# A change to a kernel

A Trainium2 kernel in raw Bass. Each change is traced through the code before it is run; then its result is given, and at the end why.

## The inputs

From the reference program:

~~~python
D_MODEL = 1024
BATCH = 1
SEQ = 256
DEPTH = 2
N_MEM = 256
HEAD_DIM = 64
ROPE_THETA = 500000.0
ROPE_FRACTION = 4
RMS_EPS = 1e-6
NEG_INF = -1e30
TINY = 1e-20
DSA_HEADS = 8
DSA_IDX_HEADS = 8
DSA_IDX_DIM = 32
DSA_TOPK = 256
DSA_QBLOCK = 128
MOBA_HEADS = 8
MOBA_BLOCK = 256
MOBA_TOPK = 3
MOBA_QBLOCK = 32
NSA_HEADS = 16
NSA_GROUPS = 4
NSA_CMP_LEN = 32
NSA_CMP_STRIDE = 16
NSA_SEL_LEN = 64
NSA_SEL_TOPK = 16
NSA_WINDOW = 512
NSA_QBLOCK = 32
NSA_FORCE = 1e4
MEM_HEADS = 4
MEM_HEAD_DIM = 128
D_FF = ((8 * D_MODEL + 3 * 256 - 1) // (3 * 256)) * 256
AB_SIZES = (DSA_HEADS * HEAD_DIM, HEAD_DIM, HEAD_DIM, DSA_IDX_HEADS * DSA_IDX_DIM, DSA_IDX_DIM, DSA_IDX_HEADS, MOBA_HEADS * HEAD_DIM, MOBA_HEADS * HEAD_DIM, MOBA_HEADS * HEAD_DIM)
AB_WIDTH = sum(AB_SIZES)
AB_MIX_WIDTH = (DSA_HEADS + MOBA_HEADS) * HEAD_DIM
C_SIZES = (NSA_HEADS * HEAD_DIM,) + (NSA_GROUPS * HEAD_DIM,) * 6 + (NSA_HEADS * 3,)
C_WIDTH = sum(C_SIZES)
C_MIX_WIDTH = NSA_HEADS * HEAD_DIM
def setup_inputs(seed=0):
    out = dict(first_inputs(seed))
    for name, value in second_inputs(seed + 1).items():
        if name != "x":
            out[name + "_2"] = value
    return out
def setup_inputs(seed=0):
    import zlib
    import numpy as np
    out = dict(_drawn_inputs(seed))
    spreads = {}
    factors = {'norm_mem': 8.0,
     'norm_mem_src': 8.0,
     'dsa_q_norm': 8.0,
     'dsa_k_norm': 8.0,
     'moba_q_norm': 8.0,
     'moba_k_norm': 6.549,
     'nsa_q_norm': 8.0,
     'nsa_kcmp_norm': 8.0,
     'nsa_ksel_norm': 8.0,
     'nsa_kwin_norm': 8.0,
     'nsa_cmp_pos_k': 8.0,
     'mem_q_norm': 8.0,
     'mem_k_norm': 8.0,
     'norm1_g_2': 3.481,
     'pool_scale_2': 8.0,
     'conv_b_2': 14.545,
     'rg_b_r_2': 44.74,
     'rg_b_i_2': 64.0,
     'norm2_g_2': 12.571,
     'router_group_b_2': 28.091,
     'router_expert_b_2': 44.747,
     'norm_f_g_2': 8.164}
    for name, (base, spread) in spreads.items():
        noise = np.random.default_rng([zlib.crc32(name.encode()), seed]).standard_normal(out[name].shape)
        drawn = base * np.exp(spread * noise) if base else spread * noise
        out[name] = jnp.asarray(drawn.astype(out[name].dtype))
    for name, factor in factors.items():
        out[name] = (out[name] * factor).astype(out[name].dtype)
    return out
~~~

## The kernel

This version passes the check below. Parts that the changes do not touch are left out, as marked.

~~~python
from contextlib import ExitStack
import math
import numpy as np
import concourse.bass as bass
from concourse import mybir
F32 = mybir.dt.float32
F32R = mybir.dt.float32r
I32 = mybir.dt.int32
ALU = mybir.AluOpType
ACT = mybir.ActivationFunctionType
AX = mybir.AxisListType.X
P = 128
T = 256
C = T // P
D = 1024
KC = D // P
# ... lines 17 to 19 left out
RING = 3
UNIT = 2048
# ... lines 22 to 38 left out
AQ, AK, AV, IQ, IK, IW, BQ, BK, BV, AB_W = 0, 512, 576, 640, 896, 928, 936, 1448, 1960, 2472
NQ, KCMP, VCMP, KSEL, VSEL, KWIN, VWIN, GT, C_W = 0, 1024, 1280, 1536, 1792, 2048, 2304, 2560, 2608
# ... lines 41 to 53 left out
        self.w, self.c0, self.width, self.k, self.evac = w, c0, width, k, evac
        self.unit, self.units, self.index = unit, -(-k // 4), index
        self.end = unit + self.units
        self.done_act, self.done_dve = done_act, done_dve
        self.order = range(self.units)
class Plan:
    def __init__(self):
        self.slabs, self.loads, self.width, self.dmas = [], [], [], []
        self.act = self.dve = 0
        self.turns, self.turn_act, self.turn_dve = 0, [0], [0]
        self.turn_in_scores = set()
        self.items = self.outs = self.emptied = 0
    def product(self, w, width, k=KC, evac="both", first=0):
        out = []
        for c0 in range(first, first + width, 512):
            n = min(512, first + width - c0)
            self.act += evac == "both"
            self.dve += 1 if evac == "both" else 2
            s = Slab(w, c0, n, k, evac, len(self.width), len(self.slabs), self.act, self.dve)
            self.slabs.append(s)
            self.loads.append(s)
            self.width += [min(4, k) * n] * s.units
            self.dmas += [1] * s.units
            out.append(s)
        return out
# ... lines 79 to 106 left out
        run = Run(n, per, self.item(n), self.outs, batch, self.emptied, tiles)
# ... lines 108 to 110 left out
    def landed(self, u):
        e = self.experts_
        if u >= e.base:
            slot = e.raw_slot(u)
# ... lines 115 to 124 left out
        self.base, self.end = base, base + 6 * N_RUN
# ... lines 126 to 134 left out
        self.prob, self.masked, self.probt = tiles
        self.n, self.per, self.first, self.outs, self.batch, self.banks = n, per, first, outs, batch, banks
# ... lines 137 to 140 left out
    def __init__(self, branches, scale, weight=None, first=None):
        self.branches, self.scale, self.weight, self.first = branches, scale, weight, first
        self.at = (0, branches[0].nk)
        self.width = branches[0].nk + branches[1].nk
def build(nc, a, out):
    ctx = ExitStack()
    with ctx:
# ... lines 148 to 152 left out
        def flag(name):
            if name not in flags:
                flags[name] = sem(name)
            return flags[name]
        raw = [sb(f"raw{i}", [P, UNIT]) for i in range(RING)]
        whi = [sb(f"whi{i}", [P, UNIT], F32R) for i in range(RING)]
        wlo = [sb(f"wlo{i}", [P, UNIT], F32R) for i in range(RING)]
        x = sb("x", [P, C, D])
        ahi, alo = sb("ahi", [P, KC, T], F32R), sb("alo", [P, KC, T], F32R)
# ... lines 162 to 164 left out
        memo = sb("memo", [P, 4096])
# ... lines 166 to 181 left out
        item_min, item_sum, item_inv = (sb(n, [P, 64]) for n in ("item_min", "item_sum", "item_inv"))
# ... lines 183 to 185 left out
        q_sum, q_y, q_t, q_u = (sb(n, [P, 2 * C])[:, :] for n in ("q_sum", "q_y", "q_t", "q_u"))
# ... lines 187 to 200 left out
        psum = [ctx.enter_context(nc.psum_tensor(f"bank{i}", [P, 512], F32)) for i in range(8)]
        G, TB, SCB = psum[0:4], psum[4:6], psum[6:8]
# ... lines 203 to 205 left out
        def zv(off, width):
            return z[:, off:off + C * width].rearrange("p (c n) -> p c n", c=C)
        def heads(view, first, n, d):
            return view[:, :, first:first + n * d].rearrange("p c (h d) -> p c h d", d=d)
        raw_loaded = [sem(f"raw_loaded{i}") for i in range(RING_E)]
        hi_done, lo_done, unit_used = (sem(n) for n in ("hi_done", "lo_done", "unit_used"))
        slab_act, slab_dve = sem("slab_emptied_act"), sem("slab_emptied_dve")
        turned, turn_act, turn_dve = sem("turned"), sem("turn_emptied_act"), sem("turn_emptied_dve")
        scored, item_masked, exped = sem("scored"), sem("item_masked"), sem("exped")
        item_weighed, prob_scaled, pved = sem("item_weighed"), sem("prob_scaled"), sem("pved")
        heads_hi, heads_lo = sem("heads_hi"), sem("heads_lo")
# ... lines 217 to 223 left out
        plan = Plan()
        L = [{}, {}]
        M = [{}, {}]
# ... lines 227 to 283 left out
        E = plan.experts()
# ... lines 285 to 290 left out
        Z0, Z1, ZM = zv(0, AB_W), zv(0, C_W), zv(0, 512)
# ... lines 292 to 364 left out
        def bank_of(s, c):
            return G[2 * (s.index % 2) + c][:, 0:s.width]
# ... lines 367 to 436 left out
        def items_mem(l):
            return [Item([Branch(feat[:, T * h + P * c:T * h + P * (c + 1)], memk[l][:, h, :], T, zero[:, :],
                                 [memv[l][:, b, P * h:P * h + P] for b in range(C)],
                                 G[h // 2][:, T * (h % 2) + P * c:T * (h % 2) + P * c + P]) for c in range(C)], P ** -0.5)
                    for h in range(4)]
# ... lines 442 to 444 left out
        def xsrc(c, k):
# ... lines 446 to 453 left out
        def _(sp):
# ... lines 455 to 457 left out
            def load_expert(u, src):
                slot, m = E.raw_slot(u), u - E.base
# ... lines 460 to 572 left out
        def _(pool):
# ... lines 574 to 591 left out
            def mem_q_scales(l):
                by_token = lambda v: v.rearrange("p (c h) -> p c h", c=C)
                pool.wait_ge(flag("heads_squared"), HEADS_SQUARED.index(f"memq{l}b") + 1)
# ... lines 595 to 604 left out
            def scale_probs(items, run, first=0):
                for t, it in enumerate(items):
                    if t < first:
                        continue
                    p_ = run.prob[(run.first + t) % 4]
                    pool.wait_ge(item_weighed, run.outs + t + 1)
                    for n in range(2):
                        nk = it.branches[n].nk
                        pn = p_[:, it.at[n]:it.at[n] + nk]
                        inv = item_inv[:, 2 * t + n:2 * t + n + 1]
                        if it.weight is None:
                            ins = pool.tensor_tensor(pn, pn, inv.broadcast_to([P, nk]), ALU.mult)
                        else:
                            ins = pool.tensor_scalar(pn, pn, inv, it.weight[:, n:n + 1], ALU.mult, ALU.mult)
                    ins.then_inc(prob_scaled, 1)
# ... lines 620 to 631 left out
            def norm_heads(v, first, gs):
                n = v.shape[2]
                r = s_y[:, first:first + C * n].rearrange("p (c h) -> p c h", c=C).unsqueeze(3).broadcast_to([P, C, n, DH])
                step(pool.tensor_tensor(v, v, r, ALU.mult))
                for u_, g in gs:
                    m = u_.shape[2]
                    ins = pool.tensor_tensor(u_, u_, gains[:, g, :].unsqueeze(1).unsqueeze(1).broadcast_to([P, C, m, DH]), ALU.mult)
                step(ins)
                return rope(v, ROPET)
            va, vq, vk = heads(Z0, AQ, 9, DH), heads(Z0, BQ, 8, DH), heads(Z0, BK, 8, DH)
            pool.wait_ge(flag("gains_in"), 16 * 8)
            pool.wait_ge(flag("rotation"), 1)
            pool.wait_ge(slab_act, L[0]["in"][1].done_act)
            pool.wait_ge(slab_dve, L[0]["in"][1].done_dve)
            step(rope(heads(Z0, IQ, 9, 32), ROPET, 4))
# ... lines 647 to 649 left out
            step(norm_heads(va, 0, [(va[:, :, 0:8, :], N_AQ), (va[:, :, 8:9, :], N_AK)]))
            for n in range(2):
                ins = pool.tensor_copy(COPIES[:, :, P + DH * n:P + DH * n + DH], Z0[:, :, AK:AV])
            ins.then_inc(flag("qk_ready0"), 1)
            for n, v, first, g in ((1, vq, 20, N_BQ), (2, vk, 36, N_BK)):
                pool.wait_ge(flag("head_scales"), n + 1)
                norm_heads(v, first, [(v, g)]).then_inc(flag("qk_ready0"), 1)
# ... lines 657 to 663 stand in the diff
            pool.memset(POST_GROUP, 0.0).then_inc(flag("cmp_cleared"), 1)
            pool.wait_ge(flag("keys_normed"), 1)
            keys_ = ((heads(Z1, KSEL, 4, DH), N_KS), (heads(Z1, KWIN, 4, DH), N_KW))
            for v, g in keys_:
                ins = pool.tensor_tensor(v, v, gains[:, g, :].unsqueeze(1).unsqueeze(1).broadcast_to([P, C, 4, DH]), ALU.mult)
            step(ins)
            step(rope(keys_[0][0], ROPET1))
            rope(keys_[1][0], ROPET1).then_inc(flag("keys_roped"), 1)
            pool.wait_ge(flag("keys_roped"), 1)
            for n, last in ((0, L[1]["q0turn"] + 2), (1, L[1]["q1turn2"] + 1)):
                pool.wait_ge(flag("q_plain1"), n + 1)
                pool.wait_ge(turned, last)
                rope(heads(Z1, NQ + 512 * n, 8, DH), ROPET1).then_inc(flag("q_roped1"), 1)
# ... lines 677 to 683 stand in the diff
            pool.wait_ge(turn_act, plan.turn_act[N["uturn"] + 6])
            for g, w in enumerate(POOL_WINDOWS):
                p_, src, span = POOLT[:, g, :], UPT[:, g, :], 1
                cur = src
                while span < w:
                    nxt = pool_sum[0] if cur is not pool_sum[0] else pool_sum[1]
# ... lines 690 to 693 left out
                step(pool.tensor_tensor(p_[:, w - 1:T], cur[:, w - 1:T], numbers[:, w - 1:w].broadcast_to([P, T - w + 1]), ALU.mult))
# ... lines 695 to 701 left out
            pool.wait_ge(slab_dve, N["out"][0].done_dve)
# ... lines 703 to 749 left out
        def _(act):
# ... lines 751 to 757 left out
            def split_to(end):
                while at[0] < min(end, E.base):
                    u = at[0]
                    hi(u, u % RING, plan.width[u], plan.landed(u))
                    at[0] += 1
            def expert_hi(u):
                slot = plan.raw_slot(u)
                act.wait_ge(raw_loaded[slot], plan.landed(u))
                act.wait_ge(unit_used, u - RING + 1)
                act.activation(whi[u % RING][:, :], RAW[slot], ACT.Copy).then_inc(hi_done, 1)
            def product(slabs, dst, src=bank_of, scale=True, ahead=2):
                for s in slabs:
                    split_to(s.end + ahead)
                    if s.evac == "both":
                        act.wait_ge(unit_used, s.end)
                        act.activation(dst(s, 0), src(s, 0), ACT.Copy, scale=row_scale[:, 0:1] if scale is True else scale
                                       ).then_inc(slab_act, 1)
            def to_t(base, batches, gain, dst):
                for b in batches:
                    act.wait_ge(turned, base + b + 1)
                    bank = turn_bank(base + b)
                    for n in range(2):
                        k = 2 * b + n
                        ins = act.activation(dst[:, k, :], bank[:, T * n:T * n + T], ACT.Copy,
                                             scale=gain(k) if callable(gain) else gain)
                    ins.then_inc(turn_act, 1)
            def squares(src, tag, scratch=2048, first=0):
                for c in range(C):
                    ins = act.activation(z[:, scratch + D * c:scratch + D * c + D], src[:, c, :], ACT.Square,
                                         accum_out=sumsq[:, first + c:first + c + 1])
                ins.then_inc(flag("rows_squared"), 1)
            def head_squares(parts, slabs, tag):
                act.wait_ge(slab_act, slabs[-1].done_act)
                act.wait_ge(slab_dve, slabs[-1].done_dve)
                for src, dst in parts:
                    ins = act.activation(dst, src, ACT.Square)
                ins.then_inc(flag("heads_squared"), 1)
            def turn_copy(n, dst):
                act.wait_ge(turned, n + 1)
                act.activation(dst, turn_bank(n)[:, 0:dst.shape[1]], ACT.Copy).then_inc(turn_act, 1)
            def attention(items, run, banks, apart=False, between=None):
                n, per = run.n, run.per
                def exp_item(i):
                    it, g = items[i], run.first + i
                    act.wait_ge(item_masked, g + 1)
                    if i >= 4:
                        act.wait_ge(turned, run.batch + i - 3)
                    for m in range(2):
                        a_, b_ = it.at[m], it.at[m] + it.branches[m].nk
                        ins = act.activation(run.prob[g % 4][:, a_:b_], run.masked[g % 2][:, a_:b_], ACT.Exp, scale=-1.0,
                                             bias=item_min[:, 2 * i + m:2 * i + m + 1],
                                             accum_out=item_sum[:, 2 * i + m:2 * i + m + 1])
                    ins.then_inc(exped, 1)
                for t in range(0, n + 8, 2):
                    if t >= 8 and (t - 6) % per == 0:
                        k = banks[(t - 6) // per - 1]
                        act.wait_ge(pved, run.outs + t - 6)
                        act.activation(ahi[:, bank_chunks(k, apart), :], G[k][:, :].rearrange("p (k t) -> p k t", k=2),
                                       ACT.Copy).then_inc(heads_hi, 1)
                    if t < n:
                        exp_item(t)
                    if 0 <= t - 4 < n:
                        i = t - 3
                        act.wait_ge(turned, run.batch + i + 1)
                        if i >= 2:
                            act.wait_ge(pved, run.outs + i - 1)
                        w = items[i].width
                        act.activation(run.probt[1][:, 0:w], TB[(run.batch + i) % 2][:, 0:w], ACT.Copy).then_inc(turn_act, 1)
                    if t < n:
# ... lines 827 to 836 stand in the diff
                        for m in range(2):
                            ins = act.activation(run.prob[t][:, T * m:T * m + T], SCB[g % 2][:, T * m:T * m + T], ACT.Exp,
                                                 scale=mem_q_scale[:, m, t:t + 1], bias=mem_bias[:, t, m:m + 1],
                                                 accum_out=item_sum[:, 2 * t + m:2 * t + m + 1])
                        ins.then_inc(exped, 1)
                    i = t - 3
                    if 0 <= i < 4 and i % 2:
                        act.wait_ge(turned, run.batch + i + 1)
                        if i >= 2:
                            act.wait_ge(pved, run.outs + i - 1)
                        act.activation(run.probt[1], TB[(run.batch + i) % 2][:, :], ACT.Copy).then_inc(turn_act, 1)
                    if t >= 5 and t % 2:
                        k = banks[(t - 5) // 2]
                        act.wait_ge(pved, run.outs + t - 3)
                        act.activation(ahi[:, 2 * k:2 * k + 2, :], G[k][:, :].rearrange("p (k t) -> p k t", k=2),
                                       ACT.Copy).then_inc(heads_hi, 1)
            def ff_up_out(b, j, static=True):
                for c in range(C):
                    if c == 0:
                        act.wait_ge(unit_used, ff_gu_unit(j))
                        if not static or ff_n(j) >= 1:
                            act.wait_ge(ff_silu, ff_n(j))
                    act.activation(silu[:, c, 0, :], up_bank(b, j, c)[:, 0:FB], ACT.Tanh, scale=half_scale[:, c:c + 1]).then_inc(ff_tanh, 1)
            def ff_hidden(j, dst=FHI):
                act.wait_ge(ff_turned, ff_n(j) + 1)
                act.activation(dst, SCB[0][:, :].rearrange("p (f t) -> p f t", f=2), ACT.Copy).then_inc(ff_hi, 1)
# ... lines 863 to 887 left out
            def group_rows(g, banks=range(2)):
                for b in banks:
                    act.wait_ge(gathered, 2 * g + b + 1)
                    act.activation(rows_of(bhi, g)[:, 4 * b:4 * b + 4, :], y_bank(g, b)[:, :].rearrange("p (k s) -> p k s", k=4),
                                   ACT.Copy).then_inc(rows_hi, 1)
            def slot_weights(g):
                act.wait_ge(weights_gathered, g + 1)
                act.activation(SLOT_W[g % 2], SCB[1][:, 0:5], ACT.Copy).then_inc(weights_out, 1)
            def picks(g):
                act.wait_ge(picks_turned, g + 1)
                act.activation(PICK_T, SCB[1][:, 256:512], ACT.Copy).then_inc(picks_out, 1)
# ... lines 899 to 958 left out
            for l in range(2):
# ... lines 960 to 966 left out
                if l == 0:
# ... lines 968 to 1010 left out
                    def first_out(t):
# ... lines 1012 to 1014 left out
                else:
# ... lines 1016 to 1024 left out
                    act.activation(HIT, HID, ACT.Tanh, scale=0.5).then_inc(flag("cmp_tanh"), 1)
# ... lines 1026 to 1040 left out
                    product(s["vg"], z1_dst, z1_src, ahead=0)
                    act.wait_ge(slab_act, s["vg"][-1].done_act)
                    act.wait_ge(slab_dve, s["vg"][-1].done_dve)
                    act.activation(GATE, Z1[:, :, GT:C_W], ACT.Tanh, scale=0.5).then_inc(flag("gates_tanh"), 1)
# ... lines 1045 to 1058 left out
                    attention(items1(), s["heads"], (2, 3, 0, 1), True, between=compressed)
                act.wait_ge(slab_dve, M[l]["kv"][-1].done_dve)
                act.activation(zv(4944, 512), memk_rows[l], ACT.Square).then_inc(flag("heads_squared"), 1)
                product(s["out"][0:1], None)
                to_t(s["mturn"], range(2), gain_of(G_MEM[l]), bhi)
                product(s["out"][1:2], None)
                split_to(s["mq"][0].end + 1)
                to_t(s["mturn"], range(2, 4), gain_of(G_MEM[l]), bhi)
# ... lines 1067 to 1090 stand in the diff
                product(s["mo"][1:2], None)
                to_t(s["fturn"], range(2, 4), gain_of(G_FFN[l]), bhi)
                act.wait_ge(slab_dve, s["mo"][-1].done_dve)
                squares(x, f"ffn{l}")
                split_to(at[0] + 1)
                act.wait_ge(flag("rows_scaled"), ROWS_SCALED.index(f"ffn{l}") + 1)
                blocks(s["ff"])
                split_to(s["ff"].base + 3 * s["ff"].n + 2)
            to_t(N["hturn"], range(4), gain_of(G_N1), ahi)
# ... lines 1100 to 1102 left out
            act.wait_ge(flag("rows_scaled"), ROWS_SCALED.index("mix2") + 1)
            for n in range(5):
                product(N["in"][n:n + 1], lambda s_, c: ZA[:, n, c, :])
# ... lines 1106 to 1111 left out
            product(N["gates"][0:1], lambda s_, c: ZG[:, c, s_.c0 - GA:s_.c0 - GA + 512])
            for k in range(8):
                if k == 2:
                    for n in range(2):
                        act.wait_ge(flag("gelu_inner"), n + 1)
                        ins = act.activation(GELU[n], GELU[n], ACT.Tanh, scale=math.sqrt(2 / math.pi))
                    ins.then_inc(flag("gelu_tanh"), 1)
                act.wait_ge(turned, N["gturn"] + k + 1)
# ... lines 1120 to 1123 left out
                act.activation(IG[:, k, :], bank[:, T:2 * T], ACT.Tanh, scale=0.5, bias=HB[:, 1, k:k + 1]).then_inc(turn_act, 1)
# ... lines 1125 to 1127 left out
            act.activation(ULT, RG, ACT.Exp, scale=-1.0).then_inc(flag("decay"), 1)
# ... lines 1129 to 1131 left out
            act.wait_ge(slab_act, N["gates"][1].done_act)
            act.wait_ge(slab_dve, N["gates"][1].done_dve)
            act.activation(ZG[:, :, 0:D], ZG[:, :, 0:D], ACT.Tanh, scale=0.5).then_inc(flag("mix_gates"), 1)
# ... lines 1135 to 1137 left out
            act.activation(RG, RG, ACT.Sqrt, scale=0.25).then_inc(flag("drive_scale"), 1)
# ... lines 1139 to 1141 left out
            def lru_hi(n):
                act.wait_ge(flag("lru_out"), n + 1)
                act.activation(ahi[:, 4 * n:4 * n + 4, :], ULT[:, 4 * n:4 * n + 4, :], ACT.Copy).then_inc(flag("lru_hi"), 1)
            lru_hi(0)
            act.wait_ge(slab_act, N["gates"][3].done_act)
            act.wait_ge(slab_dve, N["gates"][3].done_dve)
            act.activation(ZG[:, :, D:2 * D], ZG[:, :, D:2 * D], ACT.Tanh, scale=0.5).then_inc(flag("mix_gates"), 1)
# ... lines 1149 to 1189 left out
        def _(dve):
# ... lines 1191 to 1196 left out
            def split_to(end):
                while at[0] < min(end, E.base):
                    lo(at[0], at[0] % RING, plan.width[at[0]])
                    at[0] += 1
            def half_lo(part):
                u = at[0]
                half = slice(UNIT // 2 * part, UNIT // 2 * part + UNIT // 2)
                if part == 0:
                    dve.wait_ge(hi_done, u + 1)
                ins = dve.tensor_tensor(wlo[u % RING][:, half], raw[u % RING][:, half], whi[u % RING][:, half].bitcast(F32), ALU.subtract)
                if part:
                    ins.then_inc(lo_done, 1)
                    at[0] += 1
            def expert_lo_half(u, part):
                slot, half = u % RING, slice(UNIT // 2 * part, UNIT // 2 * part + UNIT // 2)
# ... lines 1212 to 1219 left out
            def product(slabs, dst, src=bank_of, scale=True, ahead=2):
                for s in slabs:
                    split_to(s.end + ahead)
                    dve.wait_ge(unit_used, s.end)
                    if s.evac == "both":
                        if scale is None:
                            dve.tensor_copy(dst(s, 1), src(s, 1)).then_inc(slab_dve, 1)
                        else:
                            dve.tensor_scalar(dst(s, 1), src(s, 1), (row_scale if scale is True else scale)[:, 1:2], None,
                                              ALU.mult).then_inc(slab_dve, 1)
                    else:
                        for c in range(C):
                            if dst is None:
                                xs = x[:, c, s.c0:s.c0 + s.width]
                                dve.tensor_tensor(xs, xs, bank_of(s, c), ALU.add).then_inc(slab_dve, 1)
                            else:
                                dst(s, c)
                if slabs[-1].evac == "dve":
                    dve.wait_ge(slab_dve, slabs[-1].done_dve)
# ... lines 1239 to 1314 left out
            def head_scales(sq, n, tag, first, more=0):
                dve.wait_ge(flag("heads_squared"), HEADS_SQUARED.index(tag) + 1)
# ... lines 1317 to 1319 left out
            def attention(items, run, banks, apart=False, between=None, ahead=None):
                n, per = run.n, run.per
                def mask_item(i):
# ... lines 1323 to 1326 left out
                    for m, b_ in enumerate(it.branches):
                        s_ = slice(it.at[m], it.at[m] + b_.nk)
# ... lines 1329 to 1331 left out
                def weigh_item(i):
                    inv = item_inv[:, 2 * i:2 * i + 2]
                    dve.wait_ge(exped, run.first + i + 1)
                    dve.reciprocal(inv, item_sum[:, 2 * i:2 * i + 2]).then_inc(item_weighed, 1)
                for t in range(0, n + 10, 2):
                    if t < n:
                        mask_item(t)
                    if t >= 10 and (t - 8) % per == 0:
                        bank_ = (t - 8) // per
                        k = banks[bank_ - 1]
                        dve.wait_ge(heads_hi, run.banks + bank_)
                        dve.tensor_tensor(alo[:, bank_chunks(k, apart), :], G[k][:, :].rearrange("p (k t) -> p k t", k=2),
                                          ahi[:, bank_chunks(k, apart), :].bitcast(F32), ALU.subtract).then_inc(heads_lo, 1)
                    if t < n:
                        mask_item(t + 1)
                    if ahead:
                        ahead(t)
                    if 0 <= t - 4 < n:
                        i = t - 4
                        dve.wait_ge(turned, run.batch + i + 1)
                        if i >= 2:
                            dve.wait_ge(pved, run.outs + i - 1)
                        w = items[i].width
                        dve.tensor_copy(run.probt[0][:, 0:w], TB[(run.batch + i) % 2][:, 0:w]).then_inc(turn_dve, 1)
# ... lines 1356 to 1362 left out
                        between(t)
                        between(t + 1)
            def mem_q_norm(l, n):
                dve.wait_ge(flag("heads_squared"), HEADS_SQUARED.index(f"memq{l}") + 1)
                ss = s_mean[:, 0:2 * C].rearrange("p (c h) -> p c h", c=C)
                step(dve.tensor_reduce(ss, heads(zv(2048, 512), 256 * n, 2, P), AX, ALU.add))
                step(dve.tensor_tensor(ss, ss, half_scale2[:, :].unsqueeze(2).broadcast_to([P, C, 2]), ALU.mult))
# ... lines 1370 to 1381 stand in the diff
                        dve.wait_ge(scored, g + 1)
# ... lines 1383 to 1388 stand in the diff
                    if t == 0:
                        dve.wait_ge(turned, second_turn + 1)
# ... lines 1391 to 1400 stand in the diff
                    if 0 <= i < 4 and i % 2 == 0:
                        dve.wait_ge(turned, run.batch + i + 1)
# ... lines 1403 to 1410 stand in the diff
                        dve.tensor_tensor(alo[:, 2 * k:2 * k + 2, :], G[k][:, :].rearrange("p (k t) -> p k t", k=2),
                                          ahi[:, 2 * k:2 * k + 2, :].bitcast(F32), ALU.subtract).then_inc(heads_lo, 1)
            def ff_silu_(b, j, static=True):
                n = b.start + j
                for c in range(C):
                    dve.wait_ge(ff_tanh, 2 * n + c + 1)
                    if c == 0 and (not static or n >= 1):
# ... lines 1418 to 1449 left out
            def add_blocks(b, l, base, gain):
                for n in range(2):
                    split_to(b.base + 3 * b.n + 1)
                    dve.wait_ge(unit_used, b.base + 3 * b.n) if n else dve.wait_ge(flag(f"ff_summed{l}"), 1)
# ... lines 1454 to 1575 left out
            for l in range(2):
# ... lines 1577 to 1582 left out
                if l == 0:
# ... lines 1584 to 1646 left out
                    def ahead(t):
# ... lines 1648 to 1650 left out
                else:
# ... lines 1652 to 1724 left out
                    def second_turn(t):
                        if t == 4:
                            turns(s["cmpturn2"], 1, lambda b: CPT[1])
                    attention(items1(), s["heads"], (2, 3, 0, 1), True, between=compressed, ahead=second_turn)
                product(s["out"][0:1], None)
                mk = heads(memk_rows[l], 0, 4, P)
# ... lines 1731 to 1733 left out
                head_norm([(heads(zv(4944, 512), 0, 4, P), mk, [(mk, mem_k_gain[:, l, :])])], P, f"mk{l}")
# ... lines 1735 to 1737 left out
                split_to(s["mq"][0].end + 1)
                to_t(s["mturn"], range(2, 4), gain_of(G_MEM[l]), bhi, blo)
                split_to(s["mq"][0].end + 2)
                row_scales(f"memq{l}")
                zm = lambda s_, c: ZM[:, c, s_.c0:s_.c0 + 256]
                product(s["mq"][0:1], zm, scale=None)
                mem_q_norm(l, 0)
# ... lines 1745 to 1751 stand in the diff
                product(s["mo"][1:2], None, ahead=1)
                split_to(s["mo"][1].end + 2)
                to_t(s["fturn"], range(2, 4), gain_of(G_FFN[l]), bhi, blo)
                row_scales(f"ffn{l}")
                blocks(s["ff"])
                add_blocks(s["ff"], l, *((N["hturn"], gain_of(G_N1)) if l else (L[1]["hturn"], gain_of(G_MIX[1]))))
            row_scales("mix2")
            def decay_rates():
# ... lines 1760 to 1776 left out
                for n, r in enumerate((R_BR, R_BI)):
# ... lines 1778 to 1786 left out
            for n in range(5):
# ... lines 1788 to 1795 left out
                if n < 2:
                    dve.wait_ge(turn_act, plan.turn_act[N["uturn"] + 2 * n + 2])
# ... lines 1798 to 1800 left out
            dve.wait_ge(turn_act, plan.turn_act[N["uturn"] + 10])
# ... lines 1802 to 1812 left out
            dve.wait_ge(turn_act, plan.turn_act[N["gturn"] + 8])
# ... lines 1814 to 1945 left out
            ahead = TB[0][:, 0:16].rearrange("p (c n) -> p c n", c=C)
# ... lines 1947 to 1978 left out
            dve.wait_ge(flag("rows_squared"), ROWS_SQUARED.index("final") + 1)
# ... lines 1980 to 1988 left out
        def _(pe):
            def mm3(dst, lhi, llo, rhi_, rlo_, start, stop):
                pe.matmul(dst, lhi, rhi_, start=start, stop=False)
                pe.matmul(dst, lhi, rlo_, start=False, stop=False)
                return pe.matmul(dst, llo, rhi_, start=False, stop=stop)
            def unit_ready(u):
                pe.wait_ge(lo_done, u + 1)
            def product(slabs, lhi, llo, between=None, left=None, ready=None):
                group = 0
                for s in slabs:
                    if s.index >= 2:
                        before = plan.slabs[s.index - 2]
                        pe.wait_ge(slab_act, before.done_act)
                        pe.wait_ge(slab_dve, before.done_dve)
                    for i in range(s.units):
                        u, nk = s.unit + i, min(4, s.k)
                        unit_ready(u)
                        if left is not None:
                            emptied(left + 2 * i + 1)
                        if ready:
                            ready(i)
                        wh, wl = (w[u % RING][:, 0:nk * s.width].rearrange("p (k n) -> p k n", k=nk) for w in (whi, wlo))
                        for c in range(C):
                            if between:
                                between(group)
                            group += 1
                            for k in range(nk):
                                kk = 4 * s.order[i] + k
                                if left is not None and (c, k) == (0, 2):
                                    emptied(left + 2 * i + 2)
# ... lines 2019 to 2024 stand in the diff
                        pe.wait_ge(turn_act, plan.turn_act[n - 1])
                    if plan.turn_dve[n - 1]:
                        pe.wait_ge(turn_dve, plan.turn_dve[n - 1])
                return turn_bank(n)
            def emptied(n):
                pe.wait_ge(turn_act, plan.turn_act[n]) if plan.turn_act[n] else None
                pe.wait_ge(turn_dve, plan.turn_dve[n]) if plan.turn_dve[n] else None
            def to_t(base, nk, src):
                for b in range(nk // 2):
# ... lines 2034 to 2037 left out
                    ins.then_inc(turned, 1)
                emptied(base + nk // 2)
            def half_t(base, part, src, sem_, count):
                pe.wait_ge(sem_, count)
                for b in (2 * part, 2 * part + 1):
                    bank = turn_free(base + b)
                    for n in range(2):
                        for c in range(C):
                            ins = pe.transpose(bank[:, T * n + P * c:T * n + P * c + P], src(c, 2 * b + n), ident[:, :])
                    ins.then_inc(turned, 1)
            def turns(base, jobs, drain=True):
                for b in range(len(jobs) // 2):
# ... lines 2050 to 2053 left out
                    ins.then_inc(turned, 1)
                if drain:
                    emptied(base + len(jobs) // 2)
            def attention(items, run, between=None):
                n = run.n
                def turn_item(i):
                    pe.wait_ge(prob_scaled, run.outs + i + 1)
# ... lines 2061 to 2063 left out
                    ins.then_inc(turned, 1)
# ... lines 2065 to 2099 left out
            def mem_attention(items, run, s_):
                for t in range(8):
                    if t < 4:
                        it, g = items[t], run.first + t
                        if t % 2 == 0:
                            emptied(s_["mqturn"] + 1 + t // 2)
                        pe.wait_ge(exped, g - 1)
                        for m, b_ in enumerate(it.branches):
                            ins = pe.matmul(SCB[g % 2][:, it.at[m]:it.at[m] + b_.nk], b_.q, b_.k, start=True, stop=True)
                        ins.then_inc(scored, 1)
                    if t == 1:
                        pe.wait_ge(slab_act, s_["mq"][1].done_act)
                        pe.wait_ge(slab_dve, s_["mq"][1].done_dve)
                        turns(s_["mqturn"] + 1, JOBSM[2:4], drain=False)
                    if 0 <= t - 3 < 4:
                        i = t - 3
                        pe.wait_ge(prob_scaled, run.outs + i + 1)
                        bank = turn_free(run.batch + i)
                        for b in range(4):
                            ins = pe.transpose(bank[:, P * b:P * b + P], run.prob[i][:, P * b:P * b + P], ident[:, :])
                        ins.then_inc(turned, 1)
                    if 0 <= t - 4 < 4:
                        i = t - 4
                        emptied(run.batch + i + 1)
                        for m, b_ in enumerate(items[i].branches):
                            for b, v in enumerate(b_.v):
                                a_ = T * m + P * b
                                ins = pe.matmul(b_.out, v, run.probt[i % 2][:, a_:a_ + P], start=b == 0, stop=b == C - 1)
                        ins.then_inc(pved, 1)
            def ff_up(b, j, static=True, between=None):
# ... lines 2130 to 2133 left out
                for half_ in range(2):
# ... lines 2135 to 2139 left out
                    slot = (s0 + half_) % RING
# ... lines 2141 to 2203 left out
            for l in range(2):
# ... lines 2205 to 2243 left out
                else:
# ... lines 2245 to 2274 left out
                    def vg_between(group):
                        if group == 0:
                            pe.wait_ge(flag("cmp_k_ready"), 1)
                            bank = turn_free(s["kcturn"])
                            pe.transpose(bank[:, 0:P], KCN.rearrange("p a d -> p (a d)"), ident[:, :]).then_inc(turned, 1)
# ... lines 2280 to 2297 left out
                    def compressed(t):
# ... lines 2299 to 2301 left out
                        if t in (2, 4):
# ... lines 2303 to 2307 left out
                            ins.then_inc(turned, 1)
                    pe.wait_ge(flag("cmp_read"), 1)
                    attention(items1(), s["heads"], between=compressed)
                product(s["out"], ahi, alo, ready=lambda i: pe.wait_ge(heads_lo, s["heads"].banks + 2 * i + 2),
                        between=lambda group:
                        half_t(s["mturn"], 0, xsrc, slab_dve, s["out"][0].done_dve) if group == 6 else None)
                def mq_between(group):
                    if group == 1:
                        half_t(s["mturn"], 1, xsrc, slab_dve, s["out"][1].done_dve)
                    if group == 3:
                        pe.wait_ge(flag("mem_k_normed"), l + 1)
                        turns(M[l]["kturn"], [lambda c, h=h: memk_rows[l][:, c, P * h:P * h + P] for h in range(4)], drain=False)
                    if group == 6:
                        pe.wait_ge(slab_act, s["mq"][0].done_act)
                        pe.wait_ge(slab_dve, s["mq"][0].done_dve)
                        turns(s["mqturn"], JOBSM[0:2], drain=False)
# ... lines 2324 to 2332 stand in the diff
                blocks(s["ff"], lambda: half_t(s["fturn"], 1, xsrc, slab_dve, s["mo"][1].done_dve),
                       lambda: half_t(following, 0, xsrc, flag(f"ff_added{l}"), 1))
            def slab_turns(n):
                s_ = N["in"][n]
                pe.wait_ge(slab_act, s_.done_act)
                pe.wait_ge(slab_dve, s_.done_dve)
                turns(N["uturn"] + 2 * n, [lambda c, k=k: ZA[:, n, c, P * k:P * k + P] for k in range(4)], drain=False)
            def in2_between(group):
                if group == 1:
                    half_t(N["hturn"], 1, xsrc, flag("ff_added1"), 2)
                elif group > 4 and group % 4 == 2:
                    slab_turns(group // 4 - 1)
            product(N["in"], ahi, alo, left=N["hturn"], between=in2_between)
            def gate_matmuls(k):
# ... lines 2347 to 2350 left out
                ins.then_inc(turned, 1)
# ... lines 2352 to 2359 left out
            def pooled_between(group):
                if group == 4:
                    pe.wait_ge(flag("pooled"), 1)
                    for b in range(2):
# ... lines 2364 to 2366 left out
                        ins.then_inc(turned, 1)
# ... lines 2368 to 2370 left out
            product(N["pb"], ahi, alo, ready=lambda i: pe.wait_ge(flag("lru_lo"), i + 1), between=lambda group:
# ... lines 2372 to 2441 left out
            def expert_up(n, bank, u):
                g = n // PER_GRP
                for h in range(2):
# ... lines 2445 to 2447 left out
                    slot = (u + h) % RING
# ... lines 2449 to 2460 left out
            def expert_down(n):
                g, u = n // PER_GRP, E.down(n)
                pe.wait_ge(x_lo, n + 1)
                for h in range(2):
                    unit_ready(u + h)
                    slot = (u + h) % RING
# ... lines 2467 to 2530 left out
~~~

## The check

Each version is built for the chip and then run in the instruction-level simulator with its race detector on. The run must end, and the outputs must be finite and agree with the reference within bounds. A version can fail by a data race, a semaphore race, a deadlock, NaN or inf, wrong values, a read of memory that it has not written, or a refusal by the build. The simulator fills memory that was never written with NaN and refuses most reads of bytes that still belong to an earlier tile. The race detector takes semaphore waits and drains, with what follows from them, as order. Queue order serves between TensorE's matmuls and transposes, except in the row-tile case below; on another engine it does not order a compute instruction's write after an earlier compute instruction's read, whatever the distance. It also counts as data races, when nothing orders them, two engines on one PSUM bank and 32-partition quadrant, reads included; two matmuls from different row tiles of one tiling mode into one bank and quadrant; and two Pool instructions in which different Q7 cores both read or both write the same 16 partitions, the cores being counted from each operand's start partition. A wait on an engine's compute instruction covers its earlier compute instructions. Most reads of SBUF or PSUM bytes last written under another tensor's name are refused, padding included.

## Change 1, to the kernel above

~~~diff
--- before.py
+++ after.py
@@ -657,7 +657,7 @@
                 pool.wait_ge(flag("qk_ready0"), n + 1)
             scale_probs(items0(), L[0]["heads"])
             mem_q_scales(0)
-            scale_probs(items_mem(0), L[0]["mheads"], 1)
+            scale_probs(items_mem(0), L[0]["mheads"], 2)
             pool.wait_ge(flag("rows_scaled"), ROWS_SCALED.index("mix1") + 1)
             pool.memset(VBLK, 0.0)
             pool.memset(HID, 0.0)
@@ -677,7 +677,7 @@
                 pool.wait_ge(flag("q_roped1"), n + 1)
             scale_probs(items1(), L[1]["heads"])
             mem_q_scales(1)
-            scale_probs(items_mem(1), L[1]["mheads"], 1)
+            scale_probs(items_mem(1), L[1]["mheads"], 2)
             pool.wait_ge(pved, L[1]["mheads"].outs + 4)
             pool.memset(GATEW, 0.0).then_inc(flag("gate_weights_zeroed"), 1)
             pool.wait_ge(turned, N["uturn"] + 10)
@@ -827,10 +827,8 @@
                         exp_item(t + 1)
                     if between:
                         between(t)
-            def mem_attention(run, banks, first_out):
+            def mem_attention(run, banks):
                 for t in range(8):
-                    if t == 2:
-                        split_to(first_out)
                     if t < 4:
                         g = run.first + t
                         act.wait_ge(item_masked, g + 1)
@@ -1067,24 +1065,22 @@
                 split_to(s["mq"][0].end + 2)
                 act.wait_ge(slab_dve, s["out"][-1].done_dve)
                 squares(x, f"memq{l}")
-                for n in range(2):
-                    product(s["mq"][n:n + 1], lambda s_, c: ZM[:, c, s_.c0:s_.c0 + 256], scale=1.0, ahead=0 if n else 2)
-                    if n:
-                        act.wait_ge(slab_act, s["mq"][1].done_act)
-                        act.wait_ge(slab_dve, s["mq"][1].done_dve)
-                        for c in range(C):
-                            for h in range(2):
-                                ins = act.activation(zv(2048, 512)[:, c, 256 + P * h:256 + P * h + P], ZM[:, c, 256 + P * h:256 + P * h + P],
-                                                     ACT.Square, accum_out=q_sum[:, 2 * c + h:2 * c + h + 1])
-                        ins.then_inc(flag("heads_squared"), 1)
-                    else:
-                        head_squares([(heads(ZM, 0, 2, P), heads(zv(2048, 512), 0, 2, P))], s["mq"][0:1], f"memq{l}")
-                    if n == 0:
-                        for b in range(2):
-                            act.wait_ge(turned, M[l]["kturn"] + 2)
-                            act.activation(memo[:, 2048 * l + 512 * b:2048 * l + 512 * b + 512],
-                                           TB[(M[l]["kturn"] + b) % 2][:, :], ACT.Copy).then_inc(turn_act, 1)
-                mem_attention(s["mheads"], (0, 1), s["mo"][0].end)
+                zm = lambda s_, c: ZM[:, c, s_.c0:s_.c0 + 256]
+                product(s["mq"][0:1], zm, scale=1.0)
+                for b in range(2):
+                    act.wait_ge(turned, M[l]["kturn"] + 2)
+                    act.activation(memo[:, 2048 * l + 512 * b:2048 * l + 512 * b + 512],
+                                   TB[(M[l]["kturn"] + b) % 2][:, :], ACT.Copy).then_inc(turn_act, 1)
+                head_squares([(heads(ZM, 0, 2, P), heads(zv(2048, 512), 0, 2, P))], s["mq"][0:1], f"memq{l}")
+                split_to(s["mo"][0].end)
+                act.wait_ge(unit_used, s["mq"][1].end)
+                for c in range(C):
+                    for h in range(2):
+                        ins = act.activation(zv(2048, 512)[:, c, 256 + P * h:256 + P * h + P], bank_of(s["mq"][1], c)[:, P * h:P * h + P],
+                                             ACT.Square, accum_out=q_sum[:, 2 * c + h:2 * c + h + 1])
+                ins.then_inc(flag("heads_squared"), 1)
+                act.activation(zm(s["mq"][1], 0), bank_of(s["mq"][1], 0), ACT.Copy).then_inc(slab_act, 1)
+                mem_attention(s["mheads"], (0, 1))
                 split_to(s["mo"][-1].end)
                 product(s["mo"][0:1], None)
                 to_t(s["fturn"], range(2), gain_of(G_FFN[l]), bhi)
@@ -1370,12 +1366,16 @@
                 rsqrt(2 * C, P)
                 step(dve.tensor_tensor(mem_q_scale[:, :, 2 * n:2 * n + 2], s_y[:, 0:2 * C].rearrange("p (c h) -> p c h", c=C),
                                        half_scale[:, :].unsqueeze(2).broadcast_to([P, C, 2]), ALU.mult))
-            def mem_attention(l, run, second_turn, banks, first_out):
+            def mem_attention(l, run, second_turn, banks):
                 def weigh(i):
                     dve.wait_ge(exped, run.first + i + 1)
                     dve.reciprocal(item_inv[:, 2 * i:2 * i + 2], item_sum[:, 2 * i:2 * i + 2]).then_inc(item_weighed, 1)
-                    if i == 0:
-                        dve.wait_ge(item_weighed, run.outs + 1)
+                def scale_item(i):
+                    dve.wait_ge(item_weighed, run.outs + i + 1)
+                    for m in range(2):
+                        pm = run.prob[i][:, T * m:T * m + T]
+                        ins = dve.tensor_tensor(pm, pm, item_inv[:, 2 * i + m:2 * i + m + 1].broadcast_to([P, T]), ALU.mult)
+                    ins.then_inc(prob_scaled, 1)
                 for t in range(8):
                     if t < 4:
                         g = run.first + t
@@ -1383,6 +1383,7 @@
                         step(dve.tensor_reduce(mem_max[:, t, :], SCB[g % 2][:, :].rearrange("p (c n) -> p c n", c=C), AX, ALU.max))
                         if t == 2:
                             weigh(1)
+                            scale_item(1)
                             dve.wait_ge(flag("mem_q_scaled"), l + 1)
                         dve.scalar_tensor_tensor(out=mem_bias[:, t, :], in0=mem_max[:, t, :], scalar=-1.0, in1=mem_q_scale[:, :, t],
                                                  op0=ALU.mult, op1=ALU.mult).then_inc(item_masked, 1)
@@ -1391,10 +1392,7 @@
                         dve.tensor_copy(feat[:, 512:1024], turn_bank(second_turn)[:, :]).then_inc(turn_dve, 1)
                     if t == 1:
                         weigh(0)
-                        for m in range(2):
-                            pm = run.prob[0][:, T * m:T * m + T]
-                            ins = dve.tensor_tensor(pm, pm, item_inv[:, m:m + 1].broadcast_to([P, T]), ALU.mult)
-                        ins.then_inc(prob_scaled, 1)
+                        scale_item(0)
                     if 3 <= t < 5:
                         weigh(t - 1)
                     i = t - 3
@@ -1403,8 +1401,8 @@
                         if i >= 2:
                             dve.wait_ge(pved, run.outs + i - 1)
                         dve.tensor_copy(run.probt[0], TB[(run.batch + i) % 2][:, :]).then_inc(turn_dve, 1)
-                    if t == 5:
-                        split_to(first_out)
+                    if t in (4, 5):
+                        half_lo(t - 4)
                     if t >= 5 and t % 2:
                         k = banks[(t - 5) // 2]
                         dve.wait_ge(heads_hi, run.banks + (t - 5) // 2 + 1)
@@ -1745,7 +1743,7 @@
                 dve.wait_ge(turned, s["mqturn"] + 1)
                 dve.tensor_copy(feat[:, 0:512], turn_bank(s["mqturn"])[:, :]).then_inc(turn_dve, 1)
                 product(s["mq"][1:2], zm, scale=None, ahead=0)
-                mem_attention(l, s["mheads"], s["mqturn"] + 1, (0, 1), s["mo"][0].end)
+                mem_attention(l, s["mheads"], s["mqturn"] + 1, (0, 1))
                 split_to(s["mo"][-1].end)
                 product(s["mo"][0:1], None)
                 to_t(s["fturn"], range(2), gain_of(G_FFN[l]), bhi, blo)
@@ -2019,6 +2017,21 @@
                                 ins = mm3(bank_of(s, c), lhi[:, kk, P * c:P * c + P], llo[:, kk, P * c:P * c + P],
                                           wh[:, k, :], wl[:, k, :], i + k == 0, 4 * i + k == s.k - 1)
                         ins.then_inc(unit_used, 1)
+            def two_banks(s, lhi, llo, second):
+                before = plan.slabs[s.index - 2]
+                pe.wait_ge(slab_act, before.done_act)
+                pe.wait_ge(slab_dve, before.done_dve)
+                unit_ready(s.unit)
+                slot = s.unit % RING
+                for h in range(2):
+                    if h:
+                        second()
+                    for c in range(C):
+                        for k in (2 * h, 2 * h + 1):
+                            w = slice(s.width * k, s.width * k + s.width)
+                            ins = mm3(bank_of(s, c), lhi[:, k, P * c:P * c + P], llo[:, k, P * c:P * c + P],
+                                      whi[slot][:, w], wlo[slot][:, w], k == 0, k == s.k - 1)
+                ins.then_inc(unit_used, 1)
             def turn_free(n):
                 if n >= 2:
                     if plan.turn_act[n - 1]:
@@ -2324,9 +2337,10 @@
                 product(s["mq"], bhi, blo, left=s["mturn"], between=mq_between)
                 emptied(M[l]["kturn"] + 2)
                 mem_attention(items_mem(l), s["mheads"], s)
-                pe.wait_ge(heads_lo, s["mheads"].banks + 2)
-                product(s["mo"], ahi, alo, between=lambda group:
-                        half_t(s["fturn"], 0, xsrc, slab_dve, s["mo"][0].done_dve) if group == 3 else None)
+                pe.wait_ge(heads_lo, s["mheads"].banks + 1)
+                two_banks(s["mo"][0], ahi, alo, lambda: pe.wait_ge(heads_lo, s["mheads"].banks + 2))
+                product(s["mo"][1:2], ahi, alo, between=lambda group:
+                        half_t(s["fturn"], 0, xsrc, slab_dve, s["mo"][0].done_dve) if group == 1 else None)
                 s["ff"].left = s["fturn"]
                 emptied(s["fturn"] + 2)
                 following = N["hturn"] if l else L[1]["hturn"]
~~~

### Trace

1. Hunks in order.
- Pool: `scale_probs(items_mem(l), ..., 2)` skips items 0 and 1; touches `prob_scaled`, `run.prob`.
- ACT `mem_attention`: the `split_to(first_out)` at t == 2 is removed.
- ACT mq block: the `memo` copies move before `head_squares`; `split_to(s["mo"][0].end)` comes earlier; the Squares read `bank_of(s["mq"][1], c)` in PSUM instead of `ZM`; the chunk 0 copy follows them.
- DVE: new `scale_item`, called for item 0 (t == 1) and item 1 (t == 2); touches `item_weighed`, `prob_scaled`.
- DVE: `split_to(first_out)` at t == 5 becomes `half_lo(0)` at t == 4 and `half_lo(1)` at t == 5; touches `wlo`, `lo_done`.
- DVE call site drops an argument.
- PE: new `two_banks` for `mo[0]`; `heads_lo` wait split in two; `mo[1]` goes through `product` with `half_t` at group 1.

2. `prob_scaled`. Before: DVE gave outs+1, Pool gave outs+2 to outs+4. Now DVE gives item 0 and item 1, Pool items 2 and 3; the total is still 4.
- Can Pool's increment overtake DVE's? Pool item 2 waits `item_weighed >= run.outs + 3`.
- That value comes from `weigh(2)` at t == 3 on DVE, issued after `scale_item(1)` at t == 2.
- The check states that a wait on an engine's compute instruction covers its earlier compute instructions, so both DVE increments precede Pool's. PE's wait for outs+2 has one possible source. Closed.

3. `scale_item(i)` reads `item_inv[:, 2i:2i+2]` after `dve.wait_ge(item_weighed, run.outs + i + 1)`, which replaces the wait removed from `weigh`. `run.prob[i]` is covered by `exped >= run.first + i + 1` in `weigh`. `weigh(1)` at t == 2 already waited `exped`, so no new cycle arises. All operands are SBUF, shape [128, 256]: legal on DVE.

4. Banks of the new Squares. `bank_of(s, c)` is `G[2 * (s.index % 2) + c][:, 0:s.width]`. With j = 2·(index % 2), chunk 0 is G[j] and chunk 1 is G[j+1]. The mq slabs are 256 wide (`ZM[:, c, s_.c0:s_.c0 + 256]`), so `P * h:P * h + P` for h = 0, 1 covers columns 0:128 and 128:256, in bounds. The loop by hand:
- c=0, h=0: G[j] 0:128, `q_sum[:, 0]`
- c=0, h=1: G[j] 128:256, `q_sum[:, 1]`
- c=1, h=0: G[j+1] 0:128, `q_sum[:, 2]`
- c=1, h=1: G[j+1] 128:256, `q_sum[:, 3]`, increments `heads_squared`

All 128 partitions are read. `act.wait_ge(unit_used, s["mq"][1].end)` orders these reads after PE's matmuls into both banks.

5. Who else reads G[j+1]? DVE runs `product(s["mq"][1:2], zm, scale=None, ahead=0)`, unchanged.
- Is the slab's evac "both"? ACT's old `product` incremented `slab_act` only under "both". The new explicit `then_inc(slab_act, 1)` and PE's wait on `s_["mq"][1].done_act` match that. Under "dve" the `dst(s, c)` branch would emit nothing, since `zm` only returns a view. So it is "both".
- DVE therefore executes `dve.wait_ge(unit_used, s.end)` and `dve.tensor_copy(dst(s, 1), src(s, 1))`, a read of G[j+1] columns 0:256 on all partitions.

6. Is ACT's read of G[j+1] ordered with DVE's read of it?
- Removed waits: `act.wait_ge(slab_act, s["mq"][1].done_act)` and `act.wait_ge(slab_dve, s["mq"][1].done_dve)`. The second was the only link from DVE's copy to the Squares.
- DVE before ACT: ACT's remaining waits are `slab_dve >= mq[0].done_dve` in `head_squares`, the `hi` waits inside `split_to(mo[0].end)`, and `unit_used >= mq[1].end`. The first names the previous slab. The last comes from PE's matmuls, which DVE's copy itself awaits. The body of `hi` is left out. Its sibling `expert_hi` waits `raw_loaded` and `unit_used >= u - RING + 1`, and for u = mq[1].end that is mq[1].end − 2.
- ACT before DVE: between `mem_q_norm(l, 0)` and the copy DVE waits `turned >= mqturn + 1`, `split_to(mq[1].end)` and `unit_used`. `mem_q_norm(l, 0)` waits for tag `memq{l}`, the first `head_squares`, not `memq{l}b`. PE's `turns(s["mqturn"], ...)` is issued at group 6, before the last matmuls of mq[1], hence not after the Squares.
- No printed wait orders the two. Both engines are released by the same value of `unit_used`.
- The Trainium skill, "PSUM — Partial Sum Buffer", states that a ScalarE read and a VectorE read on one bank and quadrant collide, even on disjoint columns. The check counts this as a data race, reads included.
- Finding: a PSUM bank conflict on G[j+1], first in layer 0.

7. Chunk 0. G[j] is read by ACT only (Squares, then the copy into `ZM[:, 0, 256:512]`). The copy's `slab_act` increment covers the earlier Squares, so later PE writes that wait `done_act` of mq[1] are ordered behind all ACT reads. PE's `mem_attention` at t == 1 holds that wait before the PV matmuls into G[0], G[1]. Safe.

8. Early `split_to(s["mo"][0].end)` on ACT. `mo` has k = 4 by `k == s.k - 1` with k up to 3, so one unit, u = mq[1].end. mq[1] has units u−2 and u−1; slot u % 3 last held u−3, the final unit of mq[0]. PE finishes it without anything ACT issues later. No deadlock on the printed lines.

9. `half_lo`. After `product(mq[1:2], ahead=0)` DVE has `at[0]` = mq[1].end = `mo[0].unit`. Part 0 waits `hi_done >= u + 1` and writes `wlo[u % 3][:, 0:1024]`; part 1 writes 1024:2048 and increments `lo_done`. Width min(4, 4)·512 = 2048 = UNIT. One unit is split, as the old `split_to(mo[0].end)` did. Counts agree.

10. `two_banks`. `before` is mq[0], whose banks mo[0] shares by index parity.
- These banks must not be G[0], G[1], since h = 0 writes both chunks while `heads_lo` has only reached banks+1 and G[1] may still be read. The slab index parity is set in lines left out; this stays open.
- h=0 reads `ahi`/`alo` chunks 0, 1 (bank k=0, `heads_lo >= banks + 1`); h=1 reads chunks 2, 3 after `second()`.
- Order of groups: (c0: k0,k1), (c1: k0,k1), (c0: k2,k3), (c1: k2,k3). Starts fall at k == 0 in two different banks, so neither clears the other's bits.
- `w` runs 0:512 to 1536:2048, in bounds. One `unit_used` increment; whether `product` gave one per unit follows from `unit_used >= s.end`, which matches.

11. `half_t` moved from group 3 to group 1. Old groups: mo[0] 0, 1; mo[1] 2, 3. New: mo[1] 0, 1. Same position. mo[1] waits on mq[1]'s evacuation via `before`.

12. Weighing. The shapes and engines are legal, so the build should accept. Counts on `prob_scaled`, `slab_act`, `lo_done` and `unit_used` agree, so no hang is expected. The unordered ACT and DVE reads of `bank_of(s["mq"][1], 1)` in step 6 lack order on every schedule and come in layer 0 before the open parity question of step 10, which would also be a race. The forecast is a data race on that PSUM bank.

Verdict before the run: it fails with a data race (chance of passing: 7 in 100).

### Result

The version failed with a data race.

~~~text
PsumBankConflict: PSUM bank conflict (core 0): DVE READ(bank1) and the earlier Activation READ(bank1) both use PSUM bank 1, partitions 0-31, and nothing orders them: the earlier instruction is Activation instruction #165 and engine DVE is only synchronized with Activation instructions through #160.
Prior Instruction I-1543 : ACT Activation out=[dt.float32@t_z_set+2944:[[9216, 128], [1, 128]], dt.float32@t_q_sum_set+3:[[4, 128], [1, 1]]] in=[dt.float32@bank1_set+128:[[512, 128], [1, 128]], 0, 1, 0] func=ActivationFunctionType.Square  update:S[heads_squared]++1
Current Instruction I-3510 : DVE TensorCopy wait:S[unit_used]>=26 out=[dt.float32@t_z_set+768:[[9216, 128], [1, 256]]] in=[dt.float32@bank1_set:[[512, 128], [1, 256]]]  update:S[slab_emptied_dve]++1
~~~

## Trying a fix

Step 6 found it: bank1 is G[j+1], Activation #165 the c=1, h=1 Square (`q_sum`+3), and DVE, synchronized through #160, runs the `unit_used`>=26 copy. The chunk 1 Squares need the removed `slab_dve` wait; chunk 0, read only by ACT, does not.

~~~diff
--- before.py
+++ after.py
@@ -1076,4 +1076,6 @@
                 act.wait_ge(unit_used, s["mq"][1].end)
                 for c in range(C):
+                    if c == 1:
+                        act.wait_ge(slab_dve, s["mq"][1].done_dve)
                     for h in range(2):
                         ins = act.activation(zv(2048, 512)[:, c, 256 + P * h:256 + P * h + P], bank_of(s["mq"][1], c)[:, P * h:P * h + P],
~~~

DVE's copy increments `slab_dve` to `done_dve`, so both chunk 1 Squares follow its read in both layers. No cycle shows: DVE reaches that copy after the first `head_squares` and the `memo` copies, both earlier on ACT. Bank 1 also settles step 10 for layer 0: mq[1] has even index, so mo[0] uses G[2] and G[3]. The main risk left is a hidden fault in the new `half_lo` or `two_banks` order. Chance of passing: 87 in 100.

The patched version passed the check.

The run confirms the cause and the cure: the patched version passed, though it was not run on a chip. The wait puts DVE's copy before both chunk 1 Squares, which still read PSUM, in both layers. It gives up their overlap with that copy, and ACT's chunk 0 copy, issued after these Squares, now follows DVE's copy too. The forecast's "mo[0] uses G[2] and G[3]" assumes that mo[0] follows mq[1] in the left-out plan lines. The check found no other fault.

## Why change 1 failed

Two engines on one PSUM bank and quadrant need an order between them, reads included. The check states it, and the Trainium skill's "PSUM — Partial Sum Buffer" agrees. Before the change the Squares read `ZM` in SBUF behind the `slab_dve` wait, and of that slab's two banks ACT read only chunk 0's. On a chip the two reads would collide if they overlapped in time (not run).

The trace in hindsight. Step 6 decided it, by the true cause. Its list of ACT's remaining waits leaves out `act.wait_ge(turned, M[l]["kturn"] + 2)` before the `memo` copies; PE raises that at group 3, with no tie to DVE's copy, so the finding stands.

The patched version keeps `two_banks` unchanged and passed, so the race that step 10 left open was not found in either layer. Steps 6 and 8 leaned on the left-out body of `hi`; steps 8 and 9 took k = 4 for `mo` from the new code, the plan lines being left out. The trace named no second fault.

To carry over. When a change moves an ACT or DVE read from an SBUF copy to the PSUM bank itself, list every other engine that reads or writes that bank in the same 32-partition quadrants, and find the wait or chain of waits that orders the two. A shared wait on the matmul's semaphore orders neither reader against the other.
